# A change to a kernel

A Trainium2 kernel in Tile. Each change is traced through the code before it is run; then its result is given, and at the end why.

## The inputs

From the reference program:

~~~python
D_MODEL = 1024
BATCH = 1
SEQ = 1024
DEPTH = 1
N_META = 16
BLOCK = 128
WINDOW = 128
HEAD_DIM = 64
A_HEADS = D_MODEL // 256
A_V_DIM = 2 * HEAD_DIM
A_WIDTH = A_HEADS * A_V_DIM
B_HEADS = D_MODEL // 128
B_KV_HEADS = max(1, B_HEADS // 4)
B_GROUP = B_HEADS // B_KV_HEADS
B_WIDTH = B_HEADS * HEAD_DIM
D_FF = -(-8 * D_MODEL // (3 * 256)) * 256
EPS = 1e-6
QA_W = A_HEADS * 2 * HEAD_DIM
KA_W = A_HEADS * 2 * HEAD_DIM
VA_W = A_WIDTH
QB_W = B_WIDTH
KB_W = B_KV_HEADS * HEAD_DIM
VB_W = B_KV_HEADS * HEAD_DIM
GATE_W = D_MODEL
PROJ_W = QA_W + KA_W + VA_W + QB_W + KB_W + VB_W + 2 * GATE_W
kernel_name = "hybrid_diffattn_swa_gated_encoder"
_drawn_inputs = setup_inputs
def setup_inputs(seed: int = 0) -> dict:
    key = jax.random.key(seed)
    ks = jax.random.split(key, 20)
    def w(k, shape, fan_in):
        return jax.random.normal(k, shape, jnp.float32) * (fan_in ** -0.5)
    def gain(k, shape):
        return 1.0 + 0.02 * jax.random.normal(k, shape, jnp.float32)
    return {
        "x": jax.random.normal(ks[0], (BATCH, SEQ, D_MODEL), jnp.float32),
        "meta_tokens": jax.random.normal(ks[1], (N_META, D_MODEL), jnp.float32),
        "norm_mix": gain(ks[2], (DEPTH, D_MODEL)),
        "w_in": w(ks[3], (DEPTH, D_MODEL, PROJ_W), D_MODEL),
        "lambda_q1": 0.1 * jax.random.normal(ks[4], (DEPTH, HEAD_DIM), jnp.float32),
        "lambda_k1": 0.1 * jax.random.normal(ks[5], (DEPTH, HEAD_DIM), jnp.float32),
        "lambda_q2": 0.1 * jax.random.normal(ks[6], (DEPTH, HEAD_DIM), jnp.float32),
        "lambda_k2": 0.1 * jax.random.normal(ks[7], (DEPTH, HEAD_DIM), jnp.float32),
        "subln_gain": gain(ks[8], (DEPTH, A_V_DIM)),
        "sink_logits": 0.5 * jax.random.normal(ks[9], (DEPTH, B_HEADS), jnp.float32),
        "w_branch_a": w(ks[10], (DEPTH, A_WIDTH, D_MODEL), A_WIDTH),
        "w_branch_b": w(ks[11], (DEPTH, B_WIDTH, D_MODEL), B_WIDTH),
        "w_out": w(ks[12], (DEPTH, D_MODEL, D_MODEL), D_MODEL),
        "norm_ffn": gain(ks[13], (DEPTH, D_MODEL)),
        "w_ff_gate": w(ks[14], (DEPTH, D_MODEL, D_FF), D_MODEL),
        "w_ff_up": w(ks[15], (DEPTH, D_MODEL, D_FF), D_MODEL),
        "w_ff_down": w(ks[16], (DEPTH, D_FF, D_MODEL), D_FF),
        "norm_final": gain(ks[17], (D_MODEL,)),
    }
def setup_inputs(seed=0):
    import zlib
    import numpy as np
    out = dict(_drawn_inputs(seed))
    spreads = {}
    factors = {'norm_mix': 3.231,
     'lambda_k1': 3.904,
     'lambda_q2': 4.143,
     'subln_gain': 6.242,
     'sink_logits': 64.0,
     'norm_ffn': 3.974,
     'norm_final': 8.264}
    for name, (base, spread) in spreads.items():
        noise = np.random.default_rng([zlib.crc32(name.encode()), seed]).standard_normal(out[name].shape)
        drawn = base * np.exp(spread * noise) if base else spread * noise
        out[name] = __import__('jax').numpy.asarray(drawn.astype(out[name].dtype))
    for name, factor in factors.items():
        out[name] = (out[name] * factor).astype(out[name].dtype)
    return out
~~~

## The kernel

This version passes the check below. Parts that the changes do not touch are left out, as marked.

~~~python
from contextlib import ExitStack
from itertools import chain
import concourse.bass as bass
import concourse.tile as tile
from concourse import mybir
from concourse.masks import make_identity
from concourse._compat import with_exitstack
F32 = mybir.dt.float32
F32R = mybir.dt.float32r
BF16 = mybir.dt.bfloat16
I32 = mybir.dt.int32
AF = mybir.ActivationFunctionType
# ... lines 13 to 16 left out
P = 128
S = 1024
D = 1024
NM = 16
L = S + NM
DC = D // P
NT = S // P
# ... lines 24 to 29 left out
EPS = 1e-6
LAMBDA_INIT = 0.2
FAR = 1e32
SC = 5
N_WAIT = 3
PP2 = 2
COMBINE_POOL = (0, 1, 2, 3)
SLOTS = "sgsgsngsgsgstntnt"
SLOTS_LAST = "sgsgsngsgsstntnt"
S_BUFS = (2, 2)
AT_BUFS = 2
# ... lines 41 to 47 stand in the diff
W_BUFS = 2
X_BUFS = 2
T_LAG = 1
V_AT = 2
E_STEPS = 1
# ... lines 53 to 61 stand in the diff
C_QA, C_KA, C_VA, C_QB, C_KB, C_VB, C_GA, C_GB = 0, 512, 1024, 1536, 2048, 2176, 2304, 3328
@with_exitstack
def encoder_block(ctx: ExitStack, tc: tile.TileContext, x, meta, norm_mix, w_in, lq1, lk1, lq2, lk2,
                  subln, sink, w_ba, w_bb, w_o, norm_ffn, w_g, w_u, w_d, norm_final, out, dbg=None):
    nc = tc.nc
    x = x[0]
    out = out[0]
    w_in, w_ba, w_bb, w_o = w_in[0], w_ba[0], w_bb[0], w_o[0]
    w_g, w_u, w_d = w_g[0], w_u[0], w_d[0]
    def f32(ap):
        return ap.bitcast(F32)
    def pool(name, side="left", space=None, bufs=1):
        kw = {} if space is None else {"space": space}
        if space is not DRAM:
            kw["reuse_waits"] = "tile"
        cm = tc.tile_pool(name=name, bufs=bufs, side=side, **kw)
        p = cm.__enter__()
        return p, lambda: cm.__exit__(None, None, None)
# ... lines 80 to 82 left out
    def bank(p, tag, name, bufs):
        return p.tile([P, 512], F32, tag=tag, name=name, bufs=bufs)
    qa_d = [dram.tile([2, P, S], F32, name=f"qa_d{h}") for h in range(AH)]
    ka_d = [dram.tile([2, P, L], F32, name=f"ka_d{h}") for h in range(AH)]
    va_d = [dram.tile([P, 2, 9, P], F32, name=f"va_d{h}") for h in range(AH)]
    g_d = [dram.tile([P, S], F32, name=f"g_d{i}") for i in range(16)]
    ya_d = [dram.tile([P, S], F32, name=f"ya_d{h}") for h in range(4)]
    yb_d = [dram.tile([P, S], F32, name=f"yb_d{h}") for h in range(4)]
# ... lines 91 to 96 left out
    def split(hi, lo, src, lo_eng):
        nc.scalar.activation(hi, src, AF.Copy)
        lo_eng.tensor_tensor(lo, src, f32(hi), ALU.subtract)
    def rstd_of(ss, n, parts, name):
        r = small.tile([P, 1], F32, tag="rstd", name=name)
        nc.gpsimd.tensor_scalar(r[:parts], ss, 1.0 / n, EPS, ALU.mult, ALU.add)
        nc.gpsimd.tensor_tensor(r[:parts], r[:parts], neg_half[:parts, 0:1], ALU.pow)
        return r
    def row(p, src, n, name):
        t = p.tile([P, n], F32, name=name, bufs=1)
        nc.sync.dma_start(t, src.broadcast_to([P, n]))
        return t
    def normed(p, src, parts, gain, name, tag="xn", bufs=2, on_pool=False):
        xn = p.tile([P, D], F32, tag=tag, name=f"xn_{name}", bufs=bufs)
        ss = small.tile([P, 1], F32, tag="ss", name=f"ss_{name}")
        nc.scalar.activation(xn[:parts], src, AF.Square, accum_out=ss[:parts])
        r = rstd_of(ss[:parts], D, parts, f"rstd_{name}")
        if on_pool:
            nc.gpsimd.tensor_scalar(xn[:parts], src, r[:parts], 1.0, ALU.mult, ALU.mult)
            nc.gpsimd.tensor_tensor(xn[:parts], xn[:parts], gain[:parts], ALU.mult)
        else:
            nc.vector.scalar_tensor_tensor(xn[:parts], src, r[:parts], gain[:parts], ALU.mult, ALU.mult)
        return xn
    def transposed(pp, xn, parts, hi, lo, at, name):
        for b in range(2):
            pt = pp(f"ptn_{name}_{b}").rearrange("p (c t) -> p c t", c=4)
            for c in range(4):
                k = 4 * b + c
                nc.tensor.transpose(pt[:, c, :parts], xn[:parts, k * P:(k + 1) * P], ident[:parts, :parts])
            h = hi[:, 4 * b:4 * b + 4, at:at + parts]
            nc.scalar.activation(h, pt[:, :, :parts], AF.Copy)
            nc.vector.tensor_tensor(lo[:, 4 * b:4 * b + 4, at:at + parts], pt[:, :, :parts], f32(h), ALU.subtract)
    acon, close_acon = pool("acon", "right")
    hpool, close_hpool = pool("hpool", "right")
    wpool, close_wpool = pool("wpool", "right")
    stage, close_stage = pool("stage", "right")
    psum2 = None
    psum1, close_psum1 = pool("psum1", space=PSUM)
    def pp_bank(name):
        return bank(psum1, "pp", name, 3 if psum1 is not psum2 else PP2)
    hT_hi = hpool.tile([P, DC, L], F32R, name="hT_hi")
    hT_lo = hpool.tile([P, DC, L], F32R, name="hT_lo")
# ... lines 139 to 144 left out
    def prep(col, name, p=None, lo_eng=None):
        w = wpool.tile([P, DC, P], F32, tag="w", name=f"w_{name}", bufs=2)
        nc.sync.dma_start(w, w_in[:, col:col + P].rearrange("(c p) n -> p c n", p=P))
        p, bufs = (p, 1) if p else (wpool, W_BUFS)
        wh = p.tile([P, DC, P], F32R, tag="wh", name=f"wh_{name}", bufs=bufs)
        wl = p.tile([P, DC, P], F32R, tag="wl", name=f"wl_{name}", bufs=bufs)
        split(wh, wl, w, lo_eng or nc.gpsimd)
# ... lines 152 to 159 left out
    def ensure(n):
        while order and len(prepped) < n:
            col = order.pop(0)
            prepped[col] = prep(col, f"c{col}", lo_eng=nc.vector if col == C_QB else None)
    turning_v = []
    def project_steps(col, chunks, name, evac):
        wh, wl = prepped.pop(col)
        terms = [(wh, hT_hi), (wh, hT_lo), (wl, hT_hi)]
        for at, n in chunks:
# ... lines 169 to 178 left out
        for i, _ in enumerate(project_steps(col, chunks, name, evac)):
# ... lines 180 to 182 left out
    def evac_split(scale, consume):
        def run(ps, at, n):
            st = stage.tile([P, 2, 512], F32R, tag="qk", name="qk_stage", bufs=QK_BUFS)
            hi, lo = st[:, 0, :n], st[:, 1, :n]
# ... lines 187 to 194 left out
    def project_v(col, name, evac):
# ... lines 196 to 198 left out
        def turn():
            for b in range(3):
                nb = 4 if b < 2 else 1
                kp = P if b < 2 else 2 * NM
                pt = pp_bank(f"pv_{name}_{b}").rearrange("p (c t) -> p c t", c=4)
# ... lines 204 to 231 left out
    def vb_evac(pt, k0, nb, kp):
        for g in range(BG):
            src = pt[:, :, 64 * g:64 * g + 64]
            hi = vb[g][:kp, k0:k0 + nb, 0:64]
            lo = vb[g][:kp, k0:k0 + nb, 64:128]
# ... lines 237 to 254 left out
    def attend_b(g, t, qb):
        nm = f"{g}_{t}"
# ... lines 257 to 260 left out
        tb = tbx[:, j0:j0 + nb, :].rearrange("p j k -> p (j k)")
# ... lines 262 to 286 left out
        def finish():
            py = bank(psum1, "by", f"bpy_{nm}", 1)
            blocks = [(k, P, (k - b0) * 144) for k in range(b0, b1)] + [(8, P, (t - b0) * 144 + P)]
            for k, kp, o in blocks:
                pt = bank(psum1, "bt", f"bpt_{nm}_{k}", 2).rearrange("p (r t) -> p r t", r=4)
# ... lines 292 to 295 left out
                lo = tr[:, 1] if k < 8 else tr[:NM, 0]
# ... lines 297 to 326 left out
        tag, bufs = ("vt", 1) if i % 3 == 2 else ("bs", 2)
# ... lines 328 to 343 left out
    for _ in range(15):
# ... lines 345 to 358 left out
    for _ in range(7):
        nc.tensor.matmul(idle, zeros[:, 0:P], zeros, start=True, stop=True)
    q1_h, q1_l = (bpool.tile([P, DC, P], F32R, tag=tag, name=f"{tag}_q1", bufs=1) for tag in ("wh", "wl"))
# ... lines 362 to 387 left out
    early += [(p_kb, DC), (p_q0, DC), (p_q1, DC)]
# ... lines 389 to 391 left out
    norm_x(NT)
# ... lines 393 to 395 left out
    turn_x(NT)
    early += [(p_kb, DC), (p_q0, DC), (p_q1, DC)]
# ... lines 398 to 400 left out
    for i in range(2):
        cols = slice(960 * i, 960 * i + 960)
        it = bpool.tile([P, 960], I32, tag="btr", name=f"it{i}", bufs=4)
        nc.gpsimd.iota(it, [[-1, 960]], base=896 - 960 * i, channel_multiplier=1)
        nc.vector.tensor_copy(dist[:, cols], it)
        neg = bpool.tile([P, 960], F32, tag="btr", name=f"neg{i}", bufs=4)
        nc.vector.tensor_scalar(neg, dist[:, cols], -1.0, None, ALU.mult)
        nc.vector.tensor_tensor(dist[:, cols], dist[:, cols], neg, ALU.max)
    far = bpool.tile([P, 384], F32, tag="btr", name="far", bufs=4)
    win = dist[:, 768:1152]
    nc.vector.tensor_scalar(far, win, 128.5, FAR, ALU.is_gt, ALU.mult)
# ... lines 412 to 421 left out
    nc.vector.tensor_scalar(gsub, gsub, 1.0 - LAMBDA_INIT, None, ALU.mult)
# ... lines 423 to 425 left out
    nc.vector.tensor_scalar(nsink, sinkb, -1.0, None, ALU.mult)
    neglam = acon.tile([P, 1], F32, name="neglam")
    lam_in = bpool.tile([P, 4, HD], F32, tag="by1", name="lam_in", bufs=2)
    for i, v in enumerate((lq1, lk1, lq2, lk2)):
        nc.sync.dma_start(lam_in[:, i, :], v.broadcast_to([P, HD]))
    lam_p = bpool.tile([P, 2, HD], F32, tag="bys", name="lam_p", bufs=1)
    nc.vector.tensor_tensor(lam_p, lam_in[:, 0::2, :], lam_in[:, 1::2, :], ALU.mult)
    lam_s = acon.tile([P, 2], F32, name="lam_s")
    nc.vector.tensor_reduce(lam_s, lam_p, AX.X, ALU.add)
    nc.scalar.activation(lam_s, lam_s, AF.Exp)
    nc.vector.tensor_scalar(neglam, lam_s[:, 1:2], lam_s[:, 0:1], LAMBDA_INIT, ALU.subtract, ALU.subtract)
# ... lines 437 to 439 left out
    def project_a(h):
# ... lines 441 to 448 left out
        def va_evac(pt, k0, nb, kp):
            vs = stage.tile([P, 2, 4, P], F32R, tag="qk", name="va_stage", bufs=QK_BUFS)
            hi, lo = vs[:kp, 0, :nb, :], vs[:kp, 1, :nb, :]
            nc.scalar.activation(hi, pt, AF.Copy)
            nc.vector.tensor_tensor(lo, pt, f32(hi), ALU.subtract)
# ... lines 454 to 457 left out
    def units_b(g, qb, pending=()):
        pending = list(pending)
        for t in range(len(pending), NT):
            if len(pending) > 1:
                pending.pop(0)()
            pending.append(attend_b(g, t, qb))
            if len(pending) > 1:
                pending.pop(0)()
        for p in pending:
            p()
    units_b(0, qb, first_b)
    project_a(0)
    project_a(1)
    qb = new_qb(1)
    project_qb(1, qb)
    units_b(1, qb)
    project_a(2)
    project_a(3)
# ... lines 476 to 486 stand in the diff
            for n, (a, b) in enumerate(((0, 0), (0, 1), (1, 0))):
                nc.tensor.matmul(ps, w[:, a, j, :], src(j, b, tk),
                                 start=(j == 0 and n == 0), stop=(j == 3 and n == 2))
    def gate_steps():
        for i in range(16):
            def g_evac(ps, at, n, i=i):
                st = gstage.tile([P, 512], F32, tag="g", name="gate_stage", bufs=G_BUFS)
                nc.scalar.copy(st, ps)
                nc.sync.dma_start(g_d[i][:, at:at + n], st)
            ensure(1)
            col = (C_GB if i < 8 else C_GA) + (i % 8) * P
            for _ in project_steps(col, Q_CHUNKS, f"g{i}", g_evac):
# ... lines 499 to 501 left out
    gstage, close_stage = pool("gstage", "right")
# ... lines 503 to 508 left out
    def load_a(h):
        p = apool
        qs, ks = [None, None], [None, None]
        for m in (1, 0):
            q = qs[m] = p.tile([P, S], F32R, tag=f"q{m}", name=f"aq{h}_{m}")
# ... lines 514 to 524 left out
    def scores_a(h, t, ld, s):
        slope = 2.0 ** -(2 * (h + 1))
        qs, ks, _ = ld
        nm = f"{h}_{t}"
        mn = small.tile([P, 2, 4], F32, tag="amn", name=f"amn_{nm}")
        dn = small.tile([P, 2], F32, tag="adn", name=f"adn_{nm}")
        u0 = 896 - t * P
        for m in (1, 0):
            s[m] = s0s[t % 2] if m == 0 else apool.tile([P, L], F32, tag="s1", name=f"as1_{nm}", bufs=S_BUFS[1])
            low = far_a
            for i, (k0, n) in enumerate(A_CHUNKS):
                ps = bank(psum2, "sc", f"aps_{nm}_{m}_{k0}", SC)
# ... lines 537 to 539 left out
                parts = [(k0, min(k0 + n, S), dist[:, u0 + k0:u0 + min(k0 + n, S)])]
                if k0 + n > S:
                    parts.insert(0, (S, L, no_dist))
                for j, (a, b, far_by) in enumerate(parts):
                    nc.vector.tensor_tensor_reduce(s[m][:, a:b], ps[:, a - k0:b - k0], far_by, slope, low,
                                                   ALU.add, ALU.min, mn[:, m, i + j:i + j + 1])
                    low = mn[:, m, i + j:i + j + 1]
                if i < 2:
                    yield
            nc.scalar.activation(s[m][:, 0:L], s[m][:, 0:L], AF.Exp, bias=low, scale=-1.0, accum_out=dn[:, m:m + 1])
            nc.vector.reciprocal(dn[:, m:m + 1], dn[:, m:m + 1])
            if m:
                (nc.gpsimd if t % 4 in COMBINE_POOL else nc.vector).tensor_scalar(
                    s[1][:, 0:L], s[1][:, 0:L], dn[:, 1:2], neglam, ALU.mult, ALU.mult)
            yield
        nc.vector.scalar_tensor_tensor(s[0][:, 0:L], s[0][:, 0:L], dn[:, 0:1], s[1][:, 0:L], ALU.mult, ALU.add)
        nc.gpsimd.tensor_copy(s[0][:, L:L + 2 * NM].rearrange("p (a k) -> p a k", a=2),
                              s[0][:, S:L].unsqueeze(1).broadcast_to([P, 2, NM]))
    def transpose_a(h, t, s, at_):
        i = t % 2
        for b in range(3):
            nb = 4 if b < 2 else 1
            kp = P
            pt = bank(psum2, "sc", f"apt_{h}_{t}_{b}", SC).rearrange("p (k t) -> p k t", k=4)
            for j in range(nb):
                k = 4 * b + j
                nc.tensor.transpose(pt[:kp, j, :], s[:, k * P:k * P + kp], ident)
            hi = at_[:kp, 4 * b:4 * b + nb, 0, i * P:(i + 1) * P]
            lo = at_[:, 4 * b:4 * b + nb, 1, i * P:(i + 1) * P] if b < 2 else hi[:NM]
            nc.scalar.activation(hi, pt[:kp, :nb], AF.Copy)
            nc.vector.tensor_tensor(lo, pt[:lo.shape[0], :nb], f32(hi)[:lo.shape[0]], ALU.subtract)
            yield
    def values_a(h, t, v, at_, py):
        cols = slice(t % 4 // 2 * 256, t % 4 // 2 * 256 + 256)
        for part in range(3):
            for k in range(3 * part, 3 * part + 3):
                kp = P
                for j, (a, b) in enumerate(((0, 0), (0, 1), (1, 0)) if k < 8 else ((0, 0),)):
                    nc.tensor.matmul(py[:, cols], v[:kp, a, k, :], at_[:kp, k, b, :],
                                     start=(k == 0 and j == 0), stop=(k == 8))
            yield
    def normed_a(h, c, py):
        nm = f"{h}_{c}"
        ysq = apool.tile([P, 512], F32, tag="ysq", name=f"ysq_{nm}", bufs=1)
        nc.scalar.activation(ysq, py, AF.Square)
        yg = apool.tile([P, 512], F32, tag="yg", name=f"yg_{nm}", bufs=2)
        nc.scalar.activation(yg, py, AF.Copy, scale=gsub)
        yield
        pst = bank(psum2, "sc", f"apst_{nm}", SC)
        for i in range(4):
            nc.tensor.matmul(pst[:, i:i + 1], ysq[:, i * P:(i + 1) * P], ones, start=True, stop=True)
        f = small.tile([P, 4], F32, tag="af", name=f"af_{nm}", bufs=2)
        nc.vector.tensor_scalar(f, pst[:, 0:4], 1.0 / P, EPS, ALU.mult, ALU.add)
        nc.gpsimd.tensor_tensor(f, f, neg_half, ALU.pow)
        for _ in range(N_WAIT):
            yield
        pf = bank(psum2, "sc", f"apf_{nm}", SC)
        for i in range(4):
            nc.tensor.transpose(pf[:, i * P:(i + 1) * P], f[:, i:i + 1].broadcast_to([P, P]), ident)
        nc.vector.tensor_tensor(yg, yg, pf, ALU.mult)
# ... lines 600 to 611 left out
    def later(done):
        h, t, s, at_, v = done
        if t % 4 == 1:
            acc[0] = bank(psum2, "acc", f"apy_{h}_{t}", 1)
# ... lines 616 to 620 left out
    tiles, turning, tail = [], iter(()), []
# ... lines 622 to 624 left out
    for n in range(AH * NT + T_LAG):
        scoring, turning = iter(()), iter(())
        if n < AH * NT:
            h, t = divmod(n, NT)
# ... lines 629 to 634 left out
                at_ = apool.tile([P, 9, 2, 256], F32R, tag="at", name=f"at{h}_{t}", bufs=AT_BUFS)
            s = [None, None]
            tiles.append((h, t, s, at_, ld[2]))
# ... lines 638 to 640 left out
        for what in SLOTS if n < 3 * NT else SLOTS_LAST:
            if what == "s":
                next(scoring, None)
            elif what == "t":
                next(turning, None)
            elif what == "n":
                step_tail()
            else:
                fill(1)
        for _ in scoring:
            pass
        for _ in turning:
            pass
        if n >= T_LAG and tiles[n - T_LAG][1] % 2:
            tail.append(later(tiles[n - T_LAG]))
    n_gates[0] += HOLD
    while tail:
        step_tail()
        fill(3)
# ... lines 660 to 665 stand in the diff
    close_wpool()
    close_hpool()
# ... lines 668 to 674 stand in the diff
    def op_tile(name):
# ... lines 676 to 706 stand in the diff
    def load_ya(half):
        for i in range(2):
# ... lines 709 to 725 stand in the diff
    order_pe.__enter__()
    for o in range(DC):
# ... lines 728 to 782 stand in the diff
    order_f += [(fp, p, i) for fp in range(N_EARLY, NJ) for p in first + rest for i in range(2)]
    nf = len(order_f)
    steps = [("f", s) for s in order_f] + [("d", (p, j)) for p in order_pm for j in range(NJ)]
    a_d = {p: [dram.tile([P, 512], F32, name=f"aop_{p}_{j}") for j in range(NJ)] for p in order_pm}
    ops, prepared, used, loaded, freed = {}, [0], [0], [0], [0]
    def prepare(limit=OP_BUFS):
        while prepared[0] < len(steps):
            kind, s = steps[prepared[0]]
            need = 1 if kind == "f" else 2
            if used[0] + need > limit or (kind == "d" and prepared[0] >= nf + loaded[0]):
# ... lines 793 to 799 left out
    raws, temps, spools = {}, {}, []
    def load_unit(i, fp, ahead=None):
        src = (w_g, w_u)[i]
        if ahead is not None:
            w = ahead.rearrange("p (c n) -> p c n", n=P)
            nc.sync.dma_start(w, src[:, fp * 256:fp * 256 + P].rearrange("(c p) n -> p c n", p=P))
            raws[i, fp, 0], raws[i, fp, 1] = w[:, 0:4], w[:, 4:8]
            return
        for kh in range(2):
            w = raw_tile(f"wf{i}_{fp}_{kh}").rearrange("p (c n) -> p c n", n=256)
            nc.sync.dma_start(w, src[kh * 512:kh * 512 + 512, fp * 256:fp * 256 + 256].rearrange("(c p) n -> p c n", p=P))
            raws[i, fp, kh] = w
    def weights(i, fp, p):
        if (p == 1 and fp) or (p == 6 and fp < N_EARLY):
            load_unit(i, fp, raw_tile(f"wf{i}_{fp}") if p == 1 and fp < N_EARLY else None)
        nm = f"{i}_{fp}_{p}"
        tt = nc.vector.tensor_tensor
        a11, a12 = (raws[i, fp, kh][:, :, 0:P] for kh in range(2))
        a21, a22 = (raws[i, fp, kh][:, :, P:256] for kh in range(2)) if p not in first else (None, None)
        src = {1: a11, 2: a12, 6: a11, 7: a21, 3: a12, 4: a22}.get(p)
        if p == 6:
            s1 = temps[i, fp] = spools[0].tile([P, 4, P], F32, tag="s", name=f"s1_{nm}", bufs=S_TMP)
            tt(s1, a21, a22, ALU.add)
            tt(a21, a11, a21, ALU.subtract)
            tt(a11, s1, a11, ALU.subtract)
        elif p == 5:
            src = temps[i, fp]
        elif p == 3:
            tt(a12, a12, a11, ALU.subtract)
        op = op_tile(f"wop_{nm}").rearrange("p a (c n) -> p a c n", n=P)
        split(op[:, 0], op[:, 1], src, nc.vector if (p in first and 0 < fp < N_EARLY) or (p == 6 and not fp) else nc.gpsimd)
        return op
    wt, late, raws_d = {}, [], {}
    def load_d(p, j):
        ra = raws_d[p, j] = raw_tile(f"ra_{p}_{j}")
        def block(row, col, out):
            r = (2 * j + row) * P
            nc.sync.dma_start(out, w_d[r:r + P, col * 512:col * 512 + 512])
        nc.sync.dma_start(ra[:, 0:512], a_d[p][j])
        if p == 1:
# ... lines 840 to 842 left out
            else:
                missing.append(lambda: block(0, 1, wt["c"][:, j]))
        elif p == 2:
# ... lines 846 to 848 left out
    def ops_pm(p, j):
        nm = f"{p}_{j}"
# ... lines 851 to 853 left out
        def later(*steps):
            late.extend(steps)
        if p == 1:
            right = tmp
            later(lambda: tt(wt["a"][:, j], wt["c"][:, j], tmp, ALU.subtract))
        elif p == 2:
            right = wt["d"][:, j]
            later(lambda: tt(wt["e"][:, j], wt["b"][:, j], wt["a"][:, j], ALU.subtract))
        elif p == 6:
            right = wt["e"][:, j]
            later(lambda: tt(wt["d"][:, j], wt["d"][:, j], wt["e"][:, j], ALU.subtract))
        elif p == 5:
            right = wt["a"][:, j]
            later(lambda: tt(wt["c"][:, j], wt["b"][:, j], wt["c"][:, j], ALU.subtract))
        else:
            right = wt[{3: "b", 7: "c", 4: "d"}[p]][:, j]
        oa, ob = op_tile(f"oa_{nm}"), op_tile(f"ob_{nm}")
        split(oa[:, 0], oa[:, 1], left, nc.gpsimd if p in (7, 3, 4) else nc.vector)
        split(ob[:, 0], ob[:, 1], right, nc.vector)
        if p > 1:
            freed[0] += 1
        else:
            late.append(lambda: freed.__setitem__(0, freed[0] + 1))
        return oa, ob
    def four(t):
        return t.rearrange("p (c t) -> p c t", c=4)
    xns, sums_t, held = {}, {}, {}
    def norm_f(t):
        xn = raw_tile(f"xn_f{t}")
        ss = small.tile([P, 1], F32, tag="ss", name=f"ss_f{t}")
        nc.scalar.activation(xn, h2[t], AF.Square, accum_out=ss)
        r = rstd_of(ss, D, P, f"rstd_f{t}")
        nc.vector.scalar_tensor_tensor(xn, h2[t], r, gffn, ALU.mult, ALU.mult)
        nc.sync.dma_start(h2_d[t], h2[t])
        xns[t] = xn
    def turn_f(t):
        xn = xns.pop(t)
        half, u = divmod(t, 4)
        cols = slice(u * P, u * P + P)
# ... lines 893 to 899 stand in the diff
            pts.append(pt)
            if b or not half:
                op = b22 if half else (b11, b21)[b]
                nc.scalar.activation(op[:, 0, :, cols], pt, AF.Copy)
                nc.vector.tensor_tensor(op[:, 1, :, cols], pt, f32(op[:, 0, :, cols]), ALU.subtract)
            if not half:
                nc.scalar.copy(four(kept[:, b * 512:b * 512 + 512]), pt)
        if not half:
            held[u] = kept
            return
        kept, more = held.pop(u), h2_tile(f"ts_{u}")
        left, low = four(kept[:, 0:512]), four(kept[:, 512:])
        t1, t2 = four(more[:, 0:512]), pts[1]
        nc.vector.tensor_tensor(t1, pts[0], left, ALU.subtract)
# ... lines 914 to 963 stand in the diff
        op, b = ops.pop(("f", (fp, p, i))), b_ops[p]
# ... lines 965 to 976 stand in the diff
            if i == 0:
                c = g[key] = (p_tile if key == "11" and fp < N_EARLY else c_tile)(f"c_{nm}_{key}")
                if other is not None:
                    nc.vector.tensor_tensor(c, src, other, ALU.add)
                    src = c
                nc.scalar.activation(c, src, AF.Silu)
            else:
                if other is not None:
# ... lines 985 to 998 stand in the diff
            result("12", ps, u[6])
        else:
            result("21", ps)
            if i:
                a11, a21, a12, a22 = g["11"], g["12"], g["21"], g["22"]
                nc.sync.dma_start(a_d[1][fp], a11)
                s1, s2, s3, s4 = (c_tile(f"as{k}_{fp}") for k in range(1, 5))
                nc.vector.tensor_tensor(s1, a21, a22, ALU.add)
                nc.sync.dma_start(a_d[4][fp], a22)
                nc.vector.tensor_tensor(s3, a11, a21, ALU.subtract)
                nc.sync.dma_start(a_d[7][fp], s3)
                nc.vector.tensor_tensor(s2, s1, a11, ALU.subtract)
                nc.sync.dma_start(a_d[5][fp], s1)
                nc.sync.dma_start(a_d[6][fp], s2)
# ... lines 1013 to 1031 stand in the diff
    close_spool()
    close_pcopy()
    close_topool()
    close_bops()
    ypool, close_y = pool("ypool2")
    y = ypool.tile([P, NT, D], F32, name="y")
    wtpool, close_wt = pool("wtpool")
    wt.update({n: wtpool.tile([P, NJ, 512], F32, name=f"wd_{n}") for n in "abcde"})
    upool, close_u = pool("upool")
    nfin = upool.tile([P, D], F32, name="nfin")
    order_all = tc.manual_schedule()
    order_all.__enter__()
    for load in missing:
        load()
    sums, sets = {}, {}
    BANKS = {1: 1, 6: 1, 7: 1, 4: 1, 2: 2, 5: 5, 3: 5}
    TARGET = {1: (0, 0), 2: (0, 0), 6: (0, 1), 3: (0, 1), 5: (1, 1), 7: (1, 1), 4: (1, 0)}
    LOADS = {2: (0, 0, 0), 6: (4, 0, 1), 5: (4, 1, 1), 3: (4, 1, 0)}
    def product_d(p, j, us_):
        oa, ob = ops["d", (p, j)]
        if BANKS[p] not in sets:
            sets[BANKS[p]] = [ps_bank(f"pd_{p}_{u}") for u in range(4)]
        ps = sets[BANKS[p]]
        for u in us_:
            for k, (a, b) in enumerate(((0, 0), (0, 1), (1, 0))):
                nc.tensor.matmul(ps[u], oa[:, a, u * P:(u + 1) * P], ob[:, b, :],
                                 start=(p in (1, 2, 5) and j == 0 and k == 0),
                                 stop=(p in (2, 3, 4) and j == NJ - 1 and k == 2), skip_group_check=True)
    def evict(p, u):
        half, col = TARGET[p]
        t, cols = 4 * half + u, slice(col * 512, col * 512 + 512)
        nc.vector.tensor_tensor(y[:, t, cols], y[:, t, cols], sets[BANKS[p]][u], ALU.add)
        yield
        if p in (2, 3, 7, 4):
            if t not in sums:
                sums[t] = upool.tile([P, 2], F32, name=f"ss_o{t}")
            sq = upool.tile([P, 512], F32, tag="sq", name=f"sq_{t}_{col}", bufs=2)
            nc.scalar.activation(sq, y[:, t, cols], AF.Square, accum_out=sums[t][:, col:col + 1])
# ... lines 1070 to 1073 left out
        if p == 7:
            nc.vector.tensor_tensor(y[:, t, cols], y[:, t, cols], nfin[:, cols], ALU.mult)
            nc.vector.tensor_scalar(sums[t][:, 1:2], sums[t][:, 1:2], D * EPS, None, ALU.add)
# ... lines 1077 to 1079 left out
        o = upool.tile([P, D], F32, tag="o", name=f"o_{t}", bufs=2)
        r = small.tile([P, 1], F32, tag="rstd", name=f"rstd_o{t}")
        nc.vector.tensor_tensor(r, ss[:, 0:1], ss[:, 1:2], ALU.add)
        nc.vector.tensor_scalar(r, r, 1.0 / D, EPS, ALU.mult, ALU.add)
        nc.gpsimd.tensor_tensor(r, r, neg_half[:, 0:1], ALU.pow)
        yield
        for i in range(2):
            at = slice(i * 512, i * 512 + 512)
            nc.vector.scalar_tensor_tensor(o[:, at], y[:, t, at], r, nfin[:, at], ALU.mult, ALU.mult)
        yield
        nc.sync.dma_start(out[t * P:(t + 1) * P, :], o)
    def finish_last(t):
        ss = sums[t]
        r = small.tile([P, 1], F32, tag="rstd", name=f"rstd_o{t}")
        nc.gpsimd.tensor_scalar(r, ss[:, 0:1], ss[:, 1:2], 1.0 / D, ALU.add, ALU.mult)
        nc.gpsimd.tensor_tensor(r, r, neg_half[:, 0:1], ALU.pow)
        yield
        o = upool.tile([P, D], F32, tag="o", name=f"o_{t}", bufs=2)
        nc.vector.scalar_tensor_tensor(o[:, 0:512], y[:, t, 0:512], r, nfin[:, 0:512], ALU.mult, ALU.mult)
# ... lines 1099 to 1106 left out
    for n in range(nf, len(steps)):
        p, j = steps[n][1]
        while late:
            late.pop(0)()
        prepare()
        if p in LOADS:
            at, half, col = LOADS[p]
            if at <= j < at + 4:
                t, cols = 4 * half + j - at, slice(col * 512, col * 512 + 512)
                nc.sync.dma_start(y[:, t, cols], h2_d[t][:, cols])
        if (p, j) == (7, 0):
            nc.sync.dma_start(nfin, norm_final.rearrange("(o n) -> o n", o=1).broadcast_to([P, D]))
        if p == 4 and j >= NJ - STAGGER:
            if j == NJ - 1:
                while running:
                    advance_all()
                for u in range(4):
# ... lines 1124 to 1129 left out
                    running.append(new)
                while running:
                    advance_all()
            continue
# ... lines 1134 to 1136 left out
        if pending and j >= (5 if p == 2 else 1):
            running.append(evict(*pending.pop(0)))
# ... lines 1139 to 1149 left out
def kernel(**inputs):
# ... lines 1151 to 1157 left out
    for name in _INS:
        a = _np.ascontiguousarray(inputs[name])
        arrays[f"in_{name}_dram"] = a
        args.append(nc.dram_tensor(f"in_{name}_dram", a.shape, _mybir.dt.from_np(a.dtype), kind="ExternalInput").ap())
    for i, (shape, dtype) in enumerate(_OUTS):
        dt = _mybir.dt.from_np(_np.dtype(dtype))
        args.append(nc.dram_tensor(f"out_{i}_dram", shape, dt, kind="ExternalOutput").ap())
# ... lines 1165 to 1169 left out
~~~

## The check

Each version is built for the chip and then run in the instruction-level simulator with its race detector on. The run must end, and the outputs must be finite and agree with the reference within bounds. A version can fail by a data race, a semaphore race, a deadlock, NaN or inf, wrong values, a read of memory that it has not written, or a refusal by the build. The simulator fills memory that was never written with NaN and refuses most reads of bytes that still belong to an earlier tile. Tile gives a tile its slot at its first write; tiles of one tag take their slots in the order in which the code first writes them, while other ready work may be reordered; a deadlock over slots is found when the kernel is built. The race detector takes semaphore waits and drains, with what follows from them, as order. Queue order serves between TensorE's matmuls and transposes, except in the row-tile case below; on another engine it does not order a compute instruction's write after an earlier compute instruction's read, whatever the distance. It also counts as data races, when nothing orders them, two engines on one PSUM bank and 32-partition quadrant, reads included; two matmuls from different row tiles of one tiling mode into one bank and quadrant; and two Pool instructions in which different Q7 cores both read or both write the same 16 partitions, the cores being counted from each operand's start partition. A wait on an engine's compute instruction covers its earlier compute instructions. Most reads of SBUF or PSUM bytes last written under another tensor's name are refused, padding included.

## Change 1, to the kernel above

~~~diff
--- before.py
+++ after.py
@@ -41,7 +41,7 @@
 G_BUFS = 3
 HOLD = 36
 GT_BUFS = 4
-WB_BUFS = 5
+WB_BUFS = 7
 G_HEAD = 10
 G_FIRST = 30
 QK_BUFS = 3
@@ -53,9 +53,9 @@
 OP_BUFS = 8
 RING_RAW = 5
 PAD = 96
-P_BUFS = 7
+P_BUFS = 10
 S_TMP = 2
-C_BUFS = 8
+C_BUFS = 16
 STAGGER = 3
 NJ = NF // 2
 SCHED = dict(schedule_with_timeline_sim=True)
@@ -476,11 +476,11 @@
     flush_v()
     close_bpool()
     close_psum1()
-    def branch_w(p, o, src, nme, raw=None):
+    def branch_w(p, o, src, nme, raw=None, low=None):
         w = (raw_tile(f"wbr{nme}_{o}")[:, 0:512] if raw is None else raw).rearrange("p (c n) -> p c n", n=P)
         nc.sync.dma_start(w, src[:, o * P:(o + 1) * P].rearrange("(c p) n -> p c n", p=P))
         wh = p.tile([P, 2, 4, P], F32R, tag="wh", name=f"wbh{nme}_{o}", bufs=WB_BUFS)
-        split(wh[:, 0], wh[:, 1], w, nc.gpsimd)
+        split(wh[:, 0], wh[:, 1], w, low or nc.gpsimd)
         return wh
     def branch_mm(ps, w, src, tk):
         for j in range(4):
@@ -660,6 +660,11 @@
     order_pe.__exit__(None, None, None)
     close_apool()
     fill(1000)
+    bops, close_bops = pool("bops")
+    def half_op(p, name):
+        return p.tile([P, 2, 4, 512], F32R, name=name)
+    def block_pair(i, name, dtype):
+        return bops.tile([P, 2, 4, 512], dtype, tag=f"x{i}", name=name, bufs=1)
     ypool, close_ypool = pool("ypool")
     close_psum2()
     close_stage()
@@ -668,7 +673,9 @@
     close_acon()
     psum3, close_psum3 = pool("psum3", space=PSUM)
     def ps_bank(name):
-        return bank(psum3, "bank", name, 8)
+        return bank(psum3, "bank", name, 6)
+    def ps_bank_t(name):
+        return bank(psum3, "bank_t", name, 2)
     pad, close_pad = pool("pad", "right")
     pad.tile([P, PAD // 4], F32, name="pad")
     ring, close_ring = pool("ring", "right")
@@ -676,31 +683,27 @@
         return ring.tile([P, 2, 512], F32R, tag="op", name=name, bufs=OP_BUFS)
     def raw_tile(name):
         return ring.tile([P, 1024], F32, tag="raw", name=name, bufs=RING_RAW)
-    wos = {}
-    def prep_wo(q, c):
-        w = raw_tile(f"wo_{q}_{c}")[:, 0:512]
-        nc.sync.dma_start(w, w_o[c * P:(c + 1) * P, q * 512:q * 512 + 512])
-        wos[q, c] = op_tile(f"woh_{q}_{c}")
-        split(wos[q, c][:, 0], wos[q, c][:, 1], w, nc.gpsimd)
-    def prep_wo_pair(q, c):
-        w = raw_tile(f"wo_{q}_{c}_2").rearrange("p (c n) -> p c n", c=2)
-        nc.sync.dma_start(w, w_o[c * P:(c + 2) * P, q * 512:q * 512 + 512].rearrange("(c p) n -> p c n", p=P))
-        for i in range(2):
-            wos[q, c + i] = op_tile(f"woh_{q}_{c + i}_2")
-            split(wos[q, c + i][:, 0], wos[q, c + i][:, 1], w[:, i], nc.gpsimd)
-    tb = ypool.tile([P, DC, S], F32, name="tb")
-    ya0pool, close_ya0 = pool("ya0pool")
+    keep, close_keep = pool("keep", "right")
+    a21, a22 = (keep.tile([P, 4, 512], F32, name=f"m_{n}") for n in ("21", "22"))
+    m0, m1, ya0 = block_pair(0, "m0", F32), block_pair(1, "m1", F32), block_pair(2, "ya0", F32R)
+    a11, asum, a12, w11 = m0[:, 0], m0[:, 1], m1[:, 0], m1[:, 1]
+    def merged(o, half):
+        return ((a11, a21), (a12, a22))[o // 4][half][:, o % 4]
+    wopool, close_wo = pool("wopool", "right")
+    w12, w21 = (wopool.tile([P, 4, 512], F32, name=f"w{n}") for n in ("12", "21"))
     ybpool, close_yb = pool("ybpool")
-    first_w = [branch_w(ypool, o, w_bb, "b", tb[:, 2, o * 512:o * 512 + 512]) for o in range(2)]
+    first_w = [branch_w(ypool, o, w_bb, "b", raw) for o, raw in enumerate((a11[:, 2], asum[:, 0]))]
     yb_t = []
     for j in range(4):
-        nc.sync.dma_start(tb[:, 4 + j, :], yb_d[j])
+        raws_b = a12[:, j], w11[:, j]
+        for h in range(2):
+            nc.sync.dma_start(raws_b[h], yb_d[j][:, h * 512:h * 512 + 512])
         yb_t.append(ybpool.tile([P, 2, S], F32R, name=f"yb{j}"))
         if j % 2:
             for h in range(2):
                 cols = slice(h * 512, h * 512 + 512)
                 for k in (j - 1, j):
-                    split(yb_t[k][:, 0, cols], yb_t[k][:, 1, cols], tb[:, 4 + k, cols], nc.vector)
+                    split(yb_t[k][:, 0, cols], yb_t[k][:, 1, cols], (a12, w11)[h][:, k], nc.vector)
     def yb(j, b, tk):
         return yb_t[j][:, b, tk]
     ya_t, raw_ya = {}, {}
@@ -709,17 +712,37 @@
             raw_ya[half, i] = raw_tile(f"raw_ya{half}_{i}")
             for k in range(2):
                 nc.sync.dma_start(raw_ya[half, i][:, k * 512:k * 512 + 512], ya_d[2 * i + k][:, half * 512:half * 512 + 512])
-    def split_ya(half, j, p):
-        ya_t[half, j] = p.tile([P, 2, 512], F32R, name=f"ya{half}_{j}")
-        split(ya_t[half, j][:, 0], ya_t[half, j][:, 1], raw_ya[half, j // 2][:, j % 2 * 512:j % 2 * 512 + 512], nc.vector)
+    def split_ya(half, j):
+        hi, lo = (ya0[:, b, j] for b in range(2)) if half == 0 else (ya_t[j][:, b] for b in range(2))
+        split(hi, lo, raw_ya[half, j // 2][:, j % 2 * 512:j % 2 * 512 + 512], nc.vector)
     def ya(j, b, tk):
-        return ya_t[tk.start // 512, j][:, b]
+        return ya_t[j][:, b] if tk.start else ya0[:, b, j]
+    tt_v = nc.vector.tensor_tensor
+    t2, obpools = [None, None], {}
+    rights, lefts = {}, {}
+    def right_o(p, j):
+        if p == 6:
+            src = t2[j // 2][:, j % 2 * 512:j % 2 * 512 + 512]
+        else:
+            src = {1: w11, 2: w21, 5: w11, 3: obpools.get("w22"), 7: w12, 4: w21}[p][:, j]
+        i = (1, 2, 6, 5, 3, 7, 4).index(p) % 2
+        ob = rights[p, j] = obpools[i].tile([P, 2, 512], F32R, tag="ob_o", name=f"ob_o{p}_{j}", bufs=4)
+        split(ob[:, 0], ob[:, 1], src, nc.vector)
+    def left_o(p, j):
+        oa = lefts[p, j] = op_tile(f"oa_o{p}_{j}")
+        split(oa[:, 0], oa[:, 1], {1: a11, 2: a12, 6: asum, 5: a11, 3: a12}[p][:, j], nc.vector)
+    def left_t(p, u):
+        oa = lefts[p, u] = op_tile(f"oa_o{p}_{u}").rearrange("p a (c n) -> p a c n", n=P)
+        split(oa[:, 0], oa[:, 1], {7: a21, 4: a22}[p][:, :, u * P:(u + 1) * P], nc.vector)
+    obpools[0] = wopool
+    def load_wo(w, row, col):
+        nc.sync.dma_start(w, w_o[row * 512:row * 512 + 512, col * 512:col * 512 + 512].rearrange("(c p) n -> p c n", p=P))
     def gated(i, o, half, w, src):
         tk = slice(half * 512, half * 512 + 512)
         gt = ypool.tile([P, 512], F32, tag="gt", name=f"gt_{i}_{o}_{half}", bufs=GT_BUFS)
         nc.sync.dma_start(gt, g_d[8 * i + o][:, tk])
         nc.scalar.activation(gt, gt, AF.Sigmoid)
-        ps = ps_bank(f"ppa_{o}_{half}_{i}")
+        ps = (ps_bank_t if half else ps_bank)(f"ppa_{o}_{half}_{i}")
         branch_mm(ps, w, src, tk)
         return gt, ps, tk
     order_pe = tc.manual_schedule(engines={mybir.EngineType.PE})
@@ -728,55 +751,63 @@
         w = first_w[o] if o < 2 else branch_w(ypool, o, w_bb, "b")
         for half in range(2):
             gt, ps, tk = gated(0, o, half, w, yb)
-            nc.vector.tensor_tensor(tb[:, o, tk], gt, ps, ALU.mult)
+            nc.vector.tensor_tensor(merged(o, half), gt, ps, ALU.mult)
         if o in (1, 5):
             load_ya(o // 4)
+        if 3 <= o < 6:
+            load_wo(*((w11, 0, 0), (w12, 0, 1), (w21, 1, 0))[o - 3])
+        if o >= 4:
+            right_o(1, o - 4)
+            tt_v(w11[:, o - 4], w12[:, o - 4], w11[:, o - 4], ALU.subtract)
         if o == 6:
-            ws_a = {0: branch_w(ypool, 0, w_ba, "a")}
+            ws_a = {0: branch_w(ypool, 0, w_ba, "a", None, nc.vector)}
         if 2 <= o < 6:
-            split_ya(0, o - 2, ya0pool)
+            split_ya(0, o - 2)
     close_yb()
     yapool, close_ya = pool("yapool")
     for j in range(4):
-        split_ya(1, j, yapool)
-    mpool, close_mpool = pool("mpool", "right")
-    mT = mpool.tile([P, DC, 2, S], F32R, name="mT")
-    gffn = row(mpool, norm_ffn, D, "gffn")
-    first_f = [mpool.tile([P, 1024], F32, name=f"first_f{i}") for i in range(2)]
-    order_a = [(o, h) for b in range(0, DC, 4) for h in range(2) for o in range(b, b + 4)]
+        ya_t[j] = yapool.tile([P, 2, 512], F32R, name=f"ya1_{j}")
+        split_ya(1, j)
+    obpools[1], close_ob = pool("obpool", "right")
+    order_a = [(o, 0) for o in range(6)] + [(0, 1), (6, 0), (1, 1), (7, 0)] + [(o, 1) for o in range(2, DC)]
     for n, (o, half) in enumerate(order_a):
         if o not in ws_a:
-            ws_a[o] = branch_w(ypool, o, w_ba, "a")
+            ws_a[o] = branch_w(ypool, o, w_ba, "a", None, nc.vector)
         gt, ps, tk = gated(1, o, half, ws_a[o], ya)
         nc.vector.tensor_tensor(gt, gt, ps, ALU.mult)
-        nc.gpsimd.tensor_tensor(gt, gt, tb[:, o, tk], ALU.add)
-        split(mT[:, o, 0, tk], mT[:, o, 1, tk], gt, nc.vector)
-        if n >= 8:
-            prep_wo(0, n - 8)
+        nc.gpsimd.tensor_tensor(merged(o, half), gt, merged(o, half), ALU.add)
+        if 4 <= n < 8:
+            right_o(2, n - 4)
+            left_o(1, n - 4)
+        elif 10 <= n < 14:
+            left_o(2, n - 10)
+        if n in (6, 8, 10, 11):
+            tt_v(a21[:, o], a11[:, o], a21[:, o], ALU.subtract)
+        if n == 10:
+            w22 = obpools["w22"] = block_pair(2, "m2", F32)[:, 0]
+            load_wo(w22, 1, 1)
+        if n >= 12:
+            j = n - 12
+            tt_v(asum[:, j], a22[:, j], a21[:, j], ALU.subtract)
+            tt_v(a11[:, j], asum[:, j], a11[:, j], ALU.add)
     close_ya()
-    close_ya0()
     close_ypool()
-    bops, close_bops = pool("bops")
     h2pool, close_h2 = pool("h2pool")
-    def half_op(p, name):
-        return p.tile([P, 2, 4, 512], F32R, name=name)
+    late_pool, close_late = pool("late_pool")
     def h2_tile(name):
         return h2pool.tile([P, D], F32, tag="h2", name=name, bufs=NT)
-    b11, b21, b22 = (half_op(bops, n) for n in ("b11", "b21", "b22"))
     h2 = []
     for t in range(NT):
         h2.append(h2_tile(f"h2_{t}"))
         nc.sync.dma_start(h2[t], x[t * P:(t + 1) * P, :])
+    gffn = row(late_pool, norm_ffn, D, "gffn")
+    first_f = [late_pool.tile([P, 1024], F32, name=f"first_f{i}") for i in range(2)]
     h2_d = [dram.tile([P, D], F32, name=f"h2_d{t}") for t in range(NT)]
-    def out_mm(ps, t, q, c):
-        for n, (a, b) in enumerate(((0, 0), (0, 1), (1, 0))):
-            nc.tensor.matmul(ps, mT[:, c, a, t * P:(t + 1) * P], wos[q, c][:, b],
-                             start=(c == 0 and n == 0), stop=(c == DC - 1 and n == 2))
-    def out_add(ps, t, q):
+    def out_add(t, q, ps):
         cols = slice(q * 512, q * 512 + 512)
         nc.vector.tensor_tensor(h2[t][:, cols], h2[t][:, cols], ps, ALU.add)
     first, rest, order_pm = (1, 2), (6, 5, 7, 3, 4), (1, 2, 6, 5, 7, 3, 4)
-    N_EARLY = 3
+    N_EARLY, N_KEPT = 4, 2
     order_f = [(0, p, i) for p in first for i in range(2)]
     order_f += [(fp, p, i) for fp in range(1, N_EARLY) for i in range(2) for p in first]
     order_f += [(fp, p, i) for fp in range(N_EARLY) for p in rest for i in range(2)]
@@ -893,7 +924,7 @@
         pts = []
         kept = None if half else h2_tile(f"kept_{u}")
         for b in range(2):
-            pt = four(ps_bank(f"ptn_f{t}_{b}"))
+            pt = four(ps_bank_t(f"ptn_f{t}_{b}"))
             for c in range(4):
                 k = 4 * b + c
                 nc.tensor.transpose(pt[:, c, :], xn[:, k * P:(k + 1) * P], ident)
@@ -914,50 +945,91 @@
         nc.vector.tensor_tensor(t2, t2, t1, ALU.subtract)
         nc.vector.tensor_tensor(left, t2, left, ALU.subtract)
         nc.vector.tensor_tensor(low, low, t2, ALU.subtract)
-        if u < 2:
-            nc.scalar.copy(four(more[:, 512:]), t2)
-            t2 = four(more[:, 512:])
+        nc.scalar.copy(four(more[:, 512:]), t2)
+        t2 = four(more[:, 512:])
         sums_t[u] = {5: t1, 6: t2, 7: left, 4: low}
     for i in range(2):
         load_unit(i, 0, first_f[i])
-    for q, g in ((0, 0), (1, 0), (1, 1)):
-        pss = [ps_bank(f"po_{q}_{t}") for t in range(4 * g, 4 * g + 4)]
-        for c in range(DC):
-            for i in range(4):
-                out_mm(pss[i], 4 * g + i, q, c)
-            if (q, g) == (0, 0):
-                prep_wo(1, c)
-            elif g:
-                if c % 2:
-                    prep_wo_pair(0, c - 1)
-                if 2 <= c < 6:
-                    turn_f(c - 2)
-        for i in range(4):
-            out_add(pss[i], 4 * g + i, q)
-            if (q, g) == (1, 0):
-                norm_f(i)
-    for t in range(4, NT):
-        ps = ps_bank(f"po_0_{t}_2")
-        for c in range(DC):
-            out_mm(ps, t, 0, c)
-        out_add(ps, t, 0)
-        norm_f(t)
-        if t > 5:
-            turn_f(t - 2)
+    for j in range(4):
+        if j % 2 == 0:
+            t2[j // 2] = raw_tile(f"t2_{j}")
+        tt_v(t2[j // 2][:, j % 2 * 512:j % 2 * 512 + 512], w22[:, j], w11[:, j], ALU.subtract)
+    order_t = ((7, 0), (7, 1), (7, 2), (4, 0), (7, 3), (4, 1), (4, 2), (4, 3))
+    steps_o = [(p, j) for p in (1, 2, 6, 5, 3) for j in range(4)]
+    set1 = [ps_bank(f"po_1_{u}") for u in range(4)]
+    set2 = [(ps_bank, ps_bank_t)[u // 2](f"po_2_{u}") for u in range(4)]
+    sets_o = {1: set1, 2: set2, 6: set1}
+    def product_o(p, j, u):
+        oa, ob = lefts[p, j], rights[p, j]
+        for k, (a, b) in enumerate(((0, 0), (0, 1), (1, 0))):
+            nc.tensor.matmul(sets_o[p][u], oa[:, a, u * P:(u + 1) * P], ob[:, b, :],
+                             start=(p in (1, 5) and j == 0 and k == 0),
+                             stop=(p in (2, 3) and j == 3 and k == 2), skip_group_check=True)
+    def product_t(p, u):
+        oa = lefts[p, u]
+        for j in range(4):
+            for a, b in ((0, 0), (0, 1), (1, 0)):
+                nc.tensor.matmul(set1[u], oa[:, a, j, :], rights[p, j][:, b, :], start=False,
+                                 stop=(p == 4 and j == 3 and a == 1), skip_group_check=True)
+    def ahead(n):
+        if n + 8 < 20:
+            p, j = steps_o[n + 8]
+            right_o(p, j)
+            left_o(p, j)
+        else:
+            right_o((7, 4)[n // 4 - 3], n % 4)
+            left_t(*order_t[n - 12])
+    for n, (p, j) in enumerate(steps_o):
+        if (p, j) == (5, 0):
+            sets_o[5] = sets_o[3] = [(ps_bank, ps_bank_t)[u // 2](f"po_5_{u}") for u in range(4)]
+        last = p in (5, 3) and j == 3
+        if p in (5, 3) and j == 2:
+            continue
+        for u in range(4):
+            for k in (2, 3) if last else (j,):
+                product_o(p, k, u)
+            if (p, j) == (1, 3):
+                nc.scalar.copy(set2[u], set1[u])
+            elif j == 3:
+                out_add(u + 4 * (p == 5), int(p > 2), sets_o[p][u])
+                if p == 3:
+                    norm_f(u)
+        for k in (n - 1, n) if last else (n,):
+            ahead(k)
+            if 4 <= k < 8:
+                tt_v(a12[:, k - 4], a12[:, k - 4], asum[:, k - 4], ALU.subtract)
+            elif 8 <= k < 12:
+                tt_v(w12[:, k - 8], w22[:, k - 8], w12[:, k - 8], ALU.subtract)
+            elif 12 <= k < 16:
+                tt_v(w21[:, k - 12], w21[:, k - 12], t2[(k - 12) // 2][:, k % 2 * 512:k % 2 * 512 + 512], ALU.subtract)
+    TURN_O = {2: 0, 3: 1, 4: 2, 5: 3, 6: 4}
+    b11, b21, b22 = (block_pair(i, n, F32R) for i, n in enumerate(("b11", "b21", "b22")))
+    for n, (p, u) in enumerate(order_t):
+        product_t(p, u)
+        out_add(4 + u, int(p == 7), set1[u])
+        if p == 4:
+            norm_f(4 + u)
+        if n in TURN_O:
+            turn_f(TURN_O[n])
     prepare(2 * 2)
-    close_mpool()
+    close_late()
+    close_ob()
+    close_wo()
+    close_keep()
     topool, close_topool = pool("topool", "right")
     t_ops = {p: half_op(topool, f"t_{p}") for p in (5, 6, 7, 4)}
     b_ops = {1: b11, 2: b21, 3: b22, **t_ops}
     pcopy, close_pcopy = pool("pcopy", "right")
+    sp, close_spool = pool("spool", "right")
+    spools.append(sp)
     cpools = []
     def p_tile(name):
         return pcopy.tile([P, 512], F32, tag="pc", name=name, bufs=P_BUFS)
     def c_tile(name):
         return cpools[0].tile([P, 512], F32, tag="c", name=name, bufs=C_BUFS) if cpools else p_tile(name)
-    def split_t(u):
+    def split_t(u, ps_):
         cols = slice(u * P, u * P + P)
-        for p in (6, 5, 7, 4):
+        for p in ps_:
             split(t_ops[p][:, 0, :, cols], t_ops[p][:, 1, :, cols], sums_t[u][p], nc.vector)
     st = {}
     def product_f(fp, p, i):
@@ -965,12 +1037,15 @@
         u = st.setdefault((i, fp), {})
         nm = f"{i}_{fp}"
         which = {1: "b1", 6: "b1", 7: "b1", 4: "b1", 2: "b2", 5: "b3", 3: "b3"}[p]
-        if p in (1, 2, 5):
-            u[which] = ps_bank(f"pg_{nm}_{p}")
+        late = N_KEPT <= fp < N_EARLY
+        if p in (1, 5) or (late and p == 6):
+            u[which] = (ps_bank_t if p == 5 else ps_bank)(f"pg_{nm}_{p}")
         ps = u[which]
+        if late and p == 6:
+            nc.scalar.copy(ps, u[1])
         for c in range(4):
             for n, (x, y) in enumerate(((0, 0), (0, 1), (1, 0))):
-                nc.tensor.matmul(ps, op[:, x, c, :], b[:, y, c, :], start=(p in (1, 2, 5) and c == 0 and n == 0),
+                nc.tensor.matmul(ps, op[:, x, c, :], b[:, y, c, :], start=(p in (1, 5) and c == 0 and n == 0),
                                  stop=(p in (4, 2, 3) and c == 3 and n == 2), skip_group_check=True)
         g = st.setdefault(("c", fp), {})
         def result(key, src, other=None):
@@ -985,14 +1060,16 @@
                     nc.vector.tensor_tensor(other, src, other, ALU.add)
                     src = other
                 nc.vector.tensor_tensor(g[key], g[key], src, ALU.mult)
-        if p in (1, 5):
-            u[p] = p_tile(f"p{p}_{nm}")
-            nc.scalar.copy(u[p], ps)
-        elif p == 6:
-            u[p] = p_tile(f"u2_{nm}")
+        if p == 1:
+            u["b2"] = ps if late else ps_bank(f"pg_{nm}_2")
+            if late:
+                u[1] = p_tile(f"p1_{nm}")
+            nc.scalar.copy(u[1] if late else u["b2"], ps)
+        elif p in (5, 6):
+            u[p] = c_tile(f"p{p}_{nm}")
             nc.scalar.copy(u[p], ps)
         elif p == 2:
-            result("11", ps, u[1])
+            result("11", ps)
         elif p == 7:
             result("22", ps, u[5])
         elif p == 3:
@@ -1013,19 +1090,18 @@
                 nc.vector.tensor_tensor(s4, a12, s2, ALU.subtract)
                 nc.sync.dma_start(a_d[2][fp], a12)
                 nc.sync.dma_start(a_d[3][fp], s4)
-    TURN, SPLIT = {0: 6, 2: 7}, {0: (0, 1), 1: (2,), 3: (3,)}
+    TURN = {0: 5, 2: 6, 4: 7}
+    SPLIT = {2: (0, (6, 5)), 3: (1, (6, 5)), 5: (2, (6, 5)), 7: (3, (6, 5))} | {8 + u: (u, (7, 4)) for u in range(4)}
     for n in range(nf):
         prepare()
         if n in TURN:
             turn_f(TURN[n])
-        for u in SPLIT.get(n, ()):
-            split_t(u)
-            if u == 3:
-                close_h2()
-                sp, close_spool = pool("spool")
-                spools.append(sp)
-                cp, close_cpool = pool("cpool")
-                cpools.append(cp)
+        if n in SPLIT:
+            split_t(*SPLIT[n])
+        if n == 11:
+            close_h2()
+            cp, close_cpool = pool("cpool")
+            cpools.append(cp)
         product_f(*steps[n][1])
         used[0] -= 1
     close_cpool()
~~~

### Trace

1. The hunks in order.
   - Constants: `WB_BUFS` 5→7, `P_BUFS` 7→10, `C_BUFS` 8→16.
   - `branch_w` gains an engine argument for the low half.
   - `bops` opens early, with `block_pair` tags x0..x2 of [P,2,4,512].
   - `ps_bank` drops from 8 bufs to 6, and a new PSUM tag `bank_t` has 2.
   - `tb`, `mT` and the `prep_wo` functions go. `keep`, `wopool`, `obpool`, `right_o`, `left_o` and `left_t` come in.
   - The branch loops use `merged`.
   - The output projection becomes a seven-product scheme with `set1`, `set2` and a third set.
   - `turn_f` takes `bank_t`.
   - `product_f` copies PSUM to PSUM for kept sums. `TURN` and `SPLIT` move, and `spool` moves right.

2. SBUF space, since several pools grew.
   - Old peak at `mpool`: left is `tb` 32 + wh 20 + gt 8 + ya0 16 + ya 16 = 92 KiB. Right is mT 64 + gffn 4 + first_f 8 + ring (32 + 20) = 128 KiB. Total 220 KiB plus persistent tiles.
   - New branch phase: bops 48 + wh 28 + gt 8 + yb 32 = 116; ring 52 + keep 16 + wopool (16 + 16 for `ob_o`) = 100; 216 KiB. After `close_yb`, ya 16 and obpool 16 replace yb's 32: again 216.
   - New f phase: bops 48 + h2 32 = 80; ring 52 + topool 64 + pcopy 20 + spool 4 = 140; 220 KiB. In bytes this is 225,280 on both sides, with the same 96-byte pad and the same persistent pools. After `close_h2`, cpool's 16×2 = 32 KiB takes the 32 KiB of h2.
   - No growth over a total that the build already accepts.

3. Pool order. Right stack: keep, wopool, obpool, closed as `close_ob`, `close_wo`, `close_keep`; then topool, pcopy, spool, closed at the end as spool, pcopy, topool. Left: bops, ypool, and ybpool or yapool; later h2pool, with `late_pool` closed first. Stack order holds.

4. Do the seven `wh` slots suffice for `order_a`? At n = 5, weights 0..5 are held. n = 6 is (0,1), the last use of weight 0. n = 7 needs weight 6, giving 1..6; n = 8 ends weight 1, and n = 9 takes weight 7. Never more than seven are live, and the earlier `b` weights have ended.

5. First write before read in `merged`. `first_w` raw data go to a11[:,2] and asum[:,0], and yb raw data to a12 and w11. The branch-b loop then writes a11 at o = 0..3 and a12 at o = 4..7, all under the names m0 and m1. `load_wo(w11)` at o = 3 overwrites yb raw data that both splits read earlier; Tile tracks that reuse. `right_o(1, o-4)` at o = 4 reads w11, loaded at o = 3, and the in-place subtraction there reads w12, loaded at o = 4. Sources exist.

6. Seeded accumulation: `nc.scalar.copy(set2[u], set1[u])`, then p = 2 matmuls with start only for p in (1, 5). The Trainium skill's PSUM page says engine writes do not change the written bits, and a flagless matmul adds where a bit is set. Did those banks have their bits set? Before, `branch_mm` ran 16 tiles through tag `bank` and 16 through `bank_t`, each over all 512 columns and 128 partitions, and nothing clears without then writing all columns. So the bits are set and the seed is added. The `product_f` copies land in the same, fully written slots.

7. Output-projection banks. `set1` has 4 of `bank`; `set2` has 2 of `bank` and 2 of `bank_t`: 6 + 2, full. `po_5` takes 2 + 2 once `set2` is evicted at (2,3). `turn_f` starts at order_t index 2, after the p = 3 evictions free `bank_t`. This fits exactly.

8. Right-operand ring, 4 slots per pool. Pool 0 takes p = 1, 6, 3, 4; pool 1 takes 2, 5, 7. At n = 0, `ahead` writes (6,0) after product (1,0) in code order. At n = 15, products (5,2) and (5,3) precede `ahead(14)` and `ahead(15)`. Left tiles: eight of `op`, one freed per step. No cycle here.

9. f-phase banks. fp 0: b1 for both i and b2 for both i is 4; fp 1 adds two b1 and, transiently, b2: at most 6. For fp 2 and 3, b1 is shared as b2 and freed after p = 2, with the value in `u[1]`; two of `bank` remain beside the four kept. The pc tag holds 4 `p1` and 4 early "11" tiles, 8 ≤ 10. `split_t` reads `sums_t` by n = 11, before `close_h2`. It closes.

10. The remaining user of `ps_bank` is the unedited `product_d`:
    `if BANKS[p] not in sets: sets[BANKS[p]] = [ps_bank(f"pd_{p}_{u}") for u in range(4)]`, with `BANKS = {1: 1, 6: 1, 7: 1, 4: 1, 2: 2, 5: 5, 3: 5}`. Each set is four tiles of tag `bank`. Is six enough?
    - Steps run p = 1, 2, 6, 5, 7, 3, 4, with j inside. p = 1, j = 0 writes pd_1_0..pd_1_3: four of six slots.
    - p = 6, 7 and 4 accumulate into the same tiles, since `start` holds only for p in (1, 2, 5) and the group stops at p = 4. So pd_1_u stay live until p = 4 is evicted.
    - p = 2, j = 0, the next block, needs pd_2_0..pd_2_3. pd_2_0 and pd_2_1 take slots five and six. pd_2_2 has none.
    - It must wait for a release: pd_1_u needs the p = 6, 7, 4 matmuls, later in the same order; pd_2_0 needs the later p = 2 matmuls and its eviction.
    - `order_pe = tc.manual_schedule(engines={mybir.EngineType.PE})`, entered before the branch loop, is still open here, so TensorE is held to code order: pd_2_2's matmul stands ahead of everything that could free a slot.
    - With 8 bufs the two sets fitted exactly (4 + 4), and set 5 reused set 2's slots.

11. Could a line close it? `bank_t` is idle here, but `product_d` never calls `ps_bank_t`, and its printed text is outside every hunk. `ps_bank` passes 6 on each call. The omitted lines in this phase are untouched by the change, and no printed line rebinds the name. The cycle stands.

12. Weighing: space, the seeded copies and the projection and f-phase rings hold on the printed lines. The `bank` shortage at step (2,0) of the down product is met on every schedule: eight live banks are demanded from a six-slot tag. The forecast is a slot deadlock found when the kernel is built.

Verdict before the run: it deadlocks (chance of passing: 4 in 100).

### Result

The version deadlocked.

~~~text
DeadlockException: Deadlock detected!
Tile pd_2_2_11909 (needed by I-11917, InstMatmult from kernel.py::1133) is waiting for a slot of tag 'bank' of pool 'psum3' (bufs=6); all of that tag's slots are held by pd_1_0_11645, pd_1_1_11646, pd_1_2_11647, pd_1_3_11648, pd_2_0_11907, pd_2_1_11908.
Tile oa_2_4_11924 (needed by I-11926, InstActivation from kernel.py::98) is waiting for a slot of tag 'op' of pool 'ring' (bufs=8); all of that tag's slots are held by oa_2_0_11823, oa_2_1_11850, oa_2_2_11873, oa_2_3_11896, ob_2_0_11824, ob_2_1_11851, ob_2_2_11874, ob_2_3_11897.
Tile ra_2_9_11930 (needed by I-11931, InstDMACopy from kernel.py::869) is waiting for a slot of tag 'raw' of pool 'ring' (bufs=5); all of that tag's slots are held by ra_2_4_11829, ra_2_5_11833, ra_2_6_11856, ra_2_7_11879, ra_2_8_11902.
If the tiles on a line above must be live at the same time, raise bufs= for their tag or give some of them another tag.
  line 1241, in kernel: with _tile.TileContext(nc, **SCHED) as tc:
~~~

## Trying a fix

Step 10 found this fault: `pd_2_2` waits on tag `bank` (bufs=6), held by `pd_1_0`..`pd_1_3`, `pd_2_0` and `pd_2_1`. `product_d` must take two banks of its second set, and of set 5, from the idle `bank_t`; the `op` and `raw` lines only follow.

~~~diff
--- before.py
+++ after.py
@@ -1127,5 +1127,5 @@
         oa, ob = ops["d", (p, j)]
         if BANKS[p] not in sets:
-            sets[BANKS[p]] = [ps_bank(f"pd_{p}_{u}") for u in range(4)]
+            sets[BANKS[p]] = [(ps_bank if p == 1 or u < 2 else ps_bank_t)(f"pd_{p}_{u}") for u in range(4)]
         ps = sets[BANKS[p]]
         for u in us_:
~~~

Set 1 takes four of `bank`; set 2 takes two of `bank` and two of `bank_t`: 6 + 2, both full. Set 5 reuses set 2's slots after its evictions, as before. Products 2 and 5 begin with `start=True`, so bits left in `bank_t` do not matter. PSUM and SBUF totals are unchanged. What remains is a value or race fault that the deadlock hid; the seven products and their signs recount correctly, so passing is likely. Chance of passing: 88 in 100.

The patched version passed the check.

The run confirms that the down product fits 6 + 2 slots, and the check finds no fault behind the deadlock; the patched version was not run on a chip. The patch cures the fault: the same eight tiles are live together in eight slots, with no wait added and no part of the change given up. No other printed caller of `ps_bank` needs mending. The try's claim that set 2 is evicted before set 5 takes its slots rests partly on left-out lines, since the lines that queue these evictions are not printed; the pass bears it out.

## Why change 1 failed

The rule comes from the message: a tile waits when all slots of its tag are held. Under `order_pe`, still open around the down product, TensorE keeps to code order, so a release that lies in work written later cannot come first. Before the change, `return bank(psum3, "bank", name, 8)` protected these lines: two sets of four filled the tag exactly, and set 5 followed set 2.

On a chip. The build stops while the instructions are being ordered, so no program exists and nothing reaches a chip.

The trace in hindsight. The forecast was right, and step 10 decided it.

The patched version passed, so the projection and f phases of steps 6 to 9 hold in the run as well as in the build. Step 11 leans partly on left-out lines.

To carry over. When a change lowers the `bufs` of a PSUM tag and moves slots to a new tag, count the live tiles of every caller of the old helper, including functions outside the diff such as `product_d`.
